# A change to a kernel

A Trainium2 kernel in raw Bass. Each change is traced through the code before it is run; then its result is given, and at the end why.

## The inputs

From the reference program:

~~~python
D_MODEL = 2048
BATCH = 1
SEQ = 256
DEPTH = 2
CHUNK = 64
N_MIXERS = 2
N_A = (DEPTH + N_MIXERS - 1) // N_MIXERS
N_B = DEPTH // N_MIXERS
A_HEADS = 16
A_HEAD_DIM = D_MODEL // A_HEADS
A_LEFT_CHUNKS = 8
A_PAD = A_LEFT_CHUNKS * CHUNK
A_BAND = (A_LEFT_CHUNKS + 1) * CHUNK
A_REL_CLIP = 128
B_HEADS = 8
B_QK_DIM = D_MODEL // (2 * B_HEADS)
B_V_DIM = 2 * B_QK_DIM
Q_BLOCK = 128
T5_BUCKETS = 32
T5_MAX_DIST = 128
D_FF = 4 * D_MODEL
EPS = 1e-6
NEG_INF = -1e30
kernel_name = "hybrid_chunkband_diffattn_sqrelu_trunk"
_drawn_inputs = setup_inputs
def setup_inputs(seed: int = 0) -> dict:
    key = jax.random.key(seed)
    ks = jax.random.split(key, 12)
    f32 = jnp.float32
    x = jax.random.normal(ks[0], (BATCH, SEQ, D_MODEL), f32)
    norm_g = 1.0 + 0.05 * jax.random.normal(ks[1], (DEPTH, 4, D_MODEL), f32)
    a_w_qkv = jax.random.normal(ks[2], (N_A, D_MODEL, 3 * D_MODEL), f32) * D_MODEL ** -0.5
    a_w_o = jax.random.normal(ks[3], (N_A, D_MODEL, D_MODEL), f32) * D_MODEL ** -0.5
    a_rel_bias = 0.5 * jax.random.normal(ks[4], (N_A, 2 * A_REL_CLIP + 1, A_HEADS), f32)
    b_w_qkv = jax.random.normal(ks[5], (N_B, D_MODEL, 3 * D_MODEL), f32) * D_MODEL ** -0.5
    b_w_o = jax.random.normal(ks[6], (N_B, D_MODEL, D_MODEL), f32) * D_MODEL ** -0.5
    b_lambda = 0.1 * jax.random.normal(ks[7], (N_B, 4, B_QK_DIM), f32)
    b_subln_g = 1.0 + 0.05 * jax.random.normal(ks[8], (N_B, B_V_DIM), f32)
    t5_bias = 0.5 * jax.random.normal(ks[9], (T5_BUCKETS, B_HEADS), f32)
    w_up = jax.random.normal(ks[10], (DEPTH, D_MODEL, D_FF), f32) * D_MODEL ** -0.5
    w_down = jax.random.normal(ks[11], (DEPTH, D_FF, D_MODEL), f32) * D_FF ** -0.5
    return {"x": x, "norm_g": norm_g, "a_w_qkv": a_w_qkv, "a_w_o": a_w_o,
            "a_rel_bias": a_rel_bias, "b_w_qkv": b_w_qkv, "b_w_o": b_w_o,
            "b_lambda": b_lambda, "b_subln_g": b_subln_g, "t5_bias": t5_bias,
            "w_up": w_up, "w_down": w_down}
def setup_inputs(seed=0):
    import zlib
    import numpy as np
    out = dict(_drawn_inputs(seed))
    spreads = {}
    factors = {}
    for name, (base, spread) in spreads.items():
        noise = np.random.default_rng([zlib.crc32(name.encode()), seed]).standard_normal(out[name].shape)
        drawn = base * np.exp(spread * noise) if base else spread * noise
        out[name] = jnp.asarray(drawn.astype(out[name].dtype))
    for name, factor in factors.items():
        out[name] = (out[name] * factor).astype(out[name].dtype)
    return out
~~~

## The kernel

This version passes the check below. Parts that the changes do not touch are left out, as marked.

~~~python
from contextlib import ExitStack
import math
import numpy as np
import concourse.bass as bass
from concourse import mybir
F32 = mybir.dt.float32
F32R = mybir.dt.float32r
ALU = mybir.AluOpType
ACT = mybir.ActivationFunctionType
AX_X = mybir.AxisListType.X
MULT, ADD, SUB, MAX = ALU.mult, ALU.add, ALU.subtract, ALU.max
P = 128
# ... lines 13 to 16 left out
NB = 512
SUBS = 8
SLOTS = 4
def t5_runs(buckets, lo, hi):
    half = buckets // 2
# ... lines 22 to 36 left out
def trunk_kernel(nc, x, norm_g, a_w_qkv, a_w_o, a_rel_bias, b_w_qkv, b_w_o, b_lambda,
                 b_subln_g, t5_bias, w_up, w_down, out):
    _, SEQ, D = x.shape
    DEPTH = norm_g.shape[0]
    F = w_up.shape[2]
    C = D // P
    T = SEQ // P
# ... lines 44 to 47 left out
    VB = b_subln_g.shape[1]
    GROUPS = F // D
    SCALE = float(P) ** -0.5
    LAMBDA_INIT = 0.8 - 0.6 * math.exp(-0.3 * 1)
    REL = SEQ + P - 1
    assert (D, SEQ, T, C, DEPTH) == (2048, 256, 2, 16, 2) and A_HEADS == 16 and B_HEADS == 8 and VB == 256
    LOGW = SEQ + P
    QH = NB // P
    QUADS = D // NB
    BQ = QH // 2
    O = 3 * QUADS
    MLP = O + 4
    PER_LAYER = MLP + 8 * GROUPS
# ... lines 61 to 73 stand in the diff
            return ctx.enter_context(nc.sbuf_tensor(name, shape, dt))
        def sem(name):
            return ctx.enter_context(nc.semaphore(name))
        raw = sb("raw", [P, SLOTS, 4, NB])
        w_hi = sb("w_hi", [P, SLOTS, 2, NB], F32R)
        w_lo = sb("w_lo", [P, SLOTS, 2, NB], F32R)
        h = sb("h", [P, T, D])
        xT = sb("xT", [P, C, 2, SEQ], F32R)
        xT_hi, xT_lo = xT[:, :, 0, :], xT[:, :, 1, :]
        oh_hi = sb("oh_hi", [P, C, SEQ], F32R)
        oh_lo = sb("oh_lo", [P, C, SEQ], F32R)
        with (nc.sbuf_tensor("qT", [P, QH, SEQ], F32) as qT,
              nc.sbuf_tensor("kT", [P, QH, SEQ], F32) as kT,
              nc.sbuf_tensor("v", [P, T, NB], F32) as v,
              nc.sbuf_tensor("s_sb", [P, 2, LOGW], F32) as s_sb,
              nc.sbuf_tensor("p_sb", [P, QH, LOGW], F32) as p_sb,
              nc.sbuf_tensor("ojunk", [P, T, VB], F32) as ojunk,
              nc.sbuf_tensor("on_sb", [P, T, VB], F32) as on_sb):
            pass
        y = sb("y", [P, T, D])
# ... lines 94 to 96 left out
        ybank = [rl[:, 2 * t:2 * t + 2, :].rearrange("p a b -> p (a b)") for t in range(T)]
# ... lines 98 to 100 left out
        gain = sb("gain", [P, D])
        gcol = sb("gcol", [P, 2 * DEPTH, C])
# ... lines 103 to 115 left out
        ssy = sb("ssy", [P, T, 4])
        ssh = sb("ssh", [P, T, BLOCKS])
        ss = sb("ss", [P, T])
        var = sb("var", [P, T])
        rstd = sb("rstd", [P, T])
        rpre = sb("rpre", [P, T])
        rq = sb("rq", [P, T])
# ... lines 123 to 127 left out
        banks = ctx.enter_context(nc.psum_tensor("banks", [P, 8, NB], F32))
        PS = [banks[:, n, :] for n in range(8)]
        TURN = PS[4:8]
        e_dram = [nc.dram_tensor(f"e{n}_dram", [A_HEADS, P, REL + 1], F32, kind="Internal").ap() for n in range(2)]
        landed = [sem(f"raw_landed{n}") for n in range(SLOTS)]
        hi_done = sem("hi_done")
# ... lines 134 to 139 stand in the diff
        gcol_done = sem("gcol_done")
# ... lines 141 to 146 stand in the diff
        e_made = sem("e_made")
        e_stored = sem("e_stored")
        bias_landed = sem("bias_landed")
        bias_used = sem("bias_used")
        ident_done = sem("ident_done")
# ... lines 152 to 154 left out
        rstd_done = sem("rstd_done")
        h_done = sem("h_done")
# ... lines 157 to 166 left out
        hid_done = sem("hid_done")
# ... lines 168 to 177 left out
        pT_copied = sem("pT_copied")
# ... lines 179 to 183 left out
        o_split = sem("o_split")
# ... lines 185 to 187 left out
        out_done = sem("out_done")
# ... lines 189 to 192 left out
        up_w = [rows(w_up[n]) for n in range(DEPTH)]
        down_w = [rows(w_down[n]) for n in range(DEPTH)]
        def half_cols(t):
            return slice(0, SEQ) if t else slice(SEQ, LOGW)
        def at(plan, what, p):
            return [hd for hd, pos in enumerate(plan.get(what, [])) if pos == p]
        def plans(l):
            loop = dict(LOOP[l], L_BANK=(PS[6], PS[6] if l == 0 else PS[7]), T_BANK=PS[7] if l == 0 else PS[6],
                        O=PS[7], X_BANK=PS[6])
            end = dict(TAIL[l], L_BANK=(PS[6], PS[7]), T_BANK=PS[4], O=PS[5], X_BANK=PS[4])
# ... lines 203 to 209 left out
        def _(sp):
            def load(w, u, chunk, col, skip=0):
                for n in range(skip, SLOTS):
                    sp.wait_ge(lo_done, 8 * u + 2 * n + 2)
                    sp.dma_start(raw[:, n, :, :], w[:, bass.ds(chunk + 4 * n, 4), bass.ds(col, NB)]
                                 ).then_inc(landed[n], 16)
            for l in range(DEPTH):
# ... lines 217 to 222 stand in the diff
                    load(qkv_w[l], u0 + n, 0, n * D, skip=1 if l == n == 0 else 0)
                with sp.Fori(1, QUADS) as a:
                    for n in range(3):
                        load(qkv_w[l], u0 + 3 * a + n, 0, a * NB + n * D)
                for k in range(0, len(O_ORDER), 2):
                    n, s = O_ORDER[k]
                    slot = k // 2 % SLOTS
                    sp.wait_ge(lo_done, 8 * (u0 + O) + k + 2)
                    sp.dma_start(raw[:, slot, :, :], o_w[l][:, 2 * s:2 * s + 4, n * NB:(n + 1) * NB]
                                 ).then_inc(landed[slot], 16)
                with sp.Fori(0, GROUPS) as g:
                    with sp.Fori(0, 4) as i:
                        load(up_w[l], u0 + MLP + 8 * g + i, 0, g * D + i * NB)
# ... lines 236 to 244 stand in the diff
            def load_gain(n):
                if n:
                    pool.wait_ge(gain_used, 8 * n)
                pool.dma_start(gain[:, :], norm_g[n // 2, 1 + 2 * (n % 2), :].unsqueeze(0).to_broadcast([P, D])
                               ).then_inc(gain_landed, 16)
            def spread_bias(n, heads):
# ... lines 251 to 255 left out
                for hd in range(heads):
                    src = bass.AP(e_dram[n].tensor, hd * P * (REL + 1) + P - 1, [[REL, P], [1, SEQ]])
                    pool.dma_start(bias[:, hd, :], src).then_inc(bias_landed, 16)
# ... lines 259 to 299 left out
            power(7 + B_HEADS, rstd)
        @block.scalar
        def _(act):
            def split_hi(u, s, at_start=False):
                if at_start and s < 2:
                    act.wait_ge(landed[0] if s else w0_landed, 16)
                elif s % 2 == 0:
                    act.wait_ge(landed[s // 2], 16 * u + 16)
                act.wait_ge(sub_used, 8 * u + s + 1)
                act.activation(w_hi[:, s % SLOTS, :, :], raw[:, s // 2, 2 * (s % 2):2 * (s % 2) + 2, :],
                               ACT.Copy).then_inc(hi_done, 1)
            def split_ahead(u, p):
                split_hi(u + (p + AHEAD) // SUBS, (p + AHEAD) % SUBS)
            def unit_done(u):
                act.wait_ge(sub_used, 8 * u + 8 + SLOTS)
            def xT_split(n, q):
                if q == 0 and n == 0:
                    act.wait_ge(gcol_done, 1)
                act.wait_ge(tp_done, 8 * n + q + 1)
                for c in (2 * q, 2 * q + 1):
                    ins = act.activation(xT_hi[:, c, :], TURN[q % 4][:, (c % 2) * SEQ:(c % 2 + 1) * SEQ],
                                         ACT.Copy, scale=gcol[:, n, c:c + 1])
                ins.then_inc(xT_hi_done, 1)
# ... lines 323 to 329 stand in the diff
                for q in range(3):
                    xT_split(n, q)
            def entering(n, p):
                if 1 <= p <= 5:
                    xT_split(n, p + 2)
                if 1 <= p <= 4:
                    h_squares(n, p - 1)
            act.sem_inc(sub_used, SLOTS)
# ... lines 338 to 344 stand in the diff
                split_hi(0, q, at_start=True)
                xT_split(0, q)
            for l in range(DEPTH):
                u0 = l * PER_LAYER
                def attend_maps(plan, p, j0):
                    maps = 1 if l == 0 else 2
                    for hd in at(plan, "L", p):
                        for m in range(maps):
                            slot = maps * hd + m
                            act.wait_ge(max_done, j0 + slot + 1)
                            for t in range(T):
                                ins = act.activation(p_sb[:, slot, half_cols(t)], s_sb[:, slot % 2, half_cols(t)],
                                                     ACT.Exp, bias=nm[:, slot % 2, t:t + 1],
                                                     accum_out=rs[:, slot, t:t + 1])
                            ins.then_inc(probs_done, 1)
                def attend_heads(plan, p, n0, c0):
                    for hd in at(plan, "V", p):
                        n = n0 + hd
                        act.wait_ge(o_done, n + 1)
                        if l == 0:
                            act.activation(oh_hi[:, one(c0 + hd), :], plan["O"][:, 0:SEQ].unsqueeze(1), ACT.Copy
                                           ).then_inc(o_hi_done, 1)
                        else:
                            for t in range(T):
                                ins = act.activation(ojunk[:, t, :], plan["O"][:, t * VB:(t + 1) * VB], ACT.Square,
                                                     accum_out=ss[:, t:t + 1])
                            ins.then_inc(oss_done, 1)
                    for hd in at(plan, "X", p):
                        act.wait_ge(oT_done, n0 + hd + 1 - A_HEADS)
                        for e in range(VB // P):
                            ins = act.activation(oh_hi[:, one(c0 + 2 * hd + e), :],
                                                 plan["X_BANK"][:, e * SEQ:(e + 1) * SEQ].unsqueeze(1), ACT.Copy,
                                                 scale=gsubs[:, e:e + 1])
                        ins.then_inc(o_hi_done, 1)
# ... lines 379 to 382 left out
                def quad(a, attending):
                    u = u0 + 3 * a
                    for p in range(3 * SUBS):
# ... lines 386 to 391 left out
                        if p == Q_OUT:
                            unit_done(u)
                            if attending:
                                act.wait_ge(logits_done, A_HEADS * l + QH * a)
                            act.activation(qT[:, 0:2, :], PS[0][:, :].rearrange("p (a b) -> p a b", a=2), ACT.Copy
                                           ).then_inc(bank_free[0], 1)
                    unit_done(u + 2)
                    if not attending:
                        act.wait_ge(rstd_done, 1 + norms0)
                    act.activation(v[:, 0, :], PS[4][:, :], ACT.Copy, scale=rpre[:, 0:1]).then_inc(bank_free[0], 1)
# ... lines 402 to 405 left out
                    act.activation(lame[:, :], lamd[:, :], ACT.Exp).then_inc(lame_done, 1)
                quad(0, False)
                with act.Fori(1, QUADS) as a:
                    quad(a, True)
# ... lines 410 to 420 stand in the diff
                    if p < len(O_ORDER):
                        split_ahead(u0 + O, p)
                        attend_heads(end, p, heads0(l, QUADS - 1), QH * (QUADS - 1))
                        attend_maps(end, p, A_HEADS * l + QH * (QUADS - 1))
                enter(2 * l + 1)
                def up_out(g, n, p):
                    if p == 0:
                        unit_done(u0 + MLP + 8 * g + n)
                        b = 4 * (n % 2)
                        act.activation(cross[:, :, :], banks[:, b:b + 4, SEQ:NB], ACT.Copy).then_inc(cross_done, 1)
                    if p == 2:
                        act.wait_ge(relu_done, 4 * GROUPS * l + 4 * g + n + 1)
                        act.activation(oh_hi[:, 4 * n:4 * n + 4, :], rl[:, :, :], ACT.Square)
                        act.activation(sq[:, :, :], rl[:, :, :], ACT.Square).then_inc(sq_done, 1)
                def y_squares(n):
                    for t in range(T):
                        act.wait_ge(bank_free[t], u0 + PER_LAYER - 4 + n + 1 + 3)
                        if n:
                            act.wait_ge(y_squared, 16 * l + 8 + 2 * (n - 1) + t + 1)
                        act.activation(ybank[t], y[:, t, n * NB:(n + 1) * NB], ACT.Square,
                                       accum_out=ssy[:, t, n:n + 1]).then_inc(y_squared, 1)
                def group(g, first=False, last=False):
                    for n in range(8):
                        u = u0 + MLP + 8 * g + n
                        for p in range(SUBS):
                            if not last or l < DEPTH - 1 or n < 7 or p + AHEAD < SUBS:
                                split_ahead(u, p)
                            if first and n == 0:
                                entering(2 * l + 1, p)
                            if 1 <= n <= 4:
                                up_out(g, n - 1, p)
                            if last and n > 4 and p == 1:
                                y_squares(n - 5)
# ... lines 454 to 458 left out
                if l < DEPTH - 1:
                    enter(2 * l + 2)
        @block.vector
        def _(dve):
            steps = [0]
            def step(ins):
                ins.then_inc(order, 1)
# ... lines 466 to 469 left out
            def split_lo(u, s):
                dve.wait_ge(hi_done, 8 * u + s + 1)
                dve.tensor_tensor(w_lo[:, s % SLOTS, :, :], raw[:, s // 2, 2 * (s % 2):2 * (s % 2) + 2, :],
                                  w_hi[:, s % SLOTS, :, :].bitcast(F32), SUB).then_inc(lo_done, 1)
            def split_ahead(u, p):
                split_lo(u + (p + AHEAD) // SUBS, (p + AHEAD) % SUBS)
            def unit_done(u):
                dve.wait_ge(sub_used, 8 * u + 8 + SLOTS)
            def power(width, n):
                dve.tensor_scalar(var[:, :], ss[:, :], 1.0 / width, EPS, MULT, ADD).then_inc(var_done, 1)
                dve.wait_ge(rstd_done, n + 1)
# ... lines 481 to 491 stand in the diff
                        xT_lo[:, c, :], TURN[q % 4][:, (c % 2) * SEQ:(c % 2 + 1) * SEQ], gcol[:, n, c:c + 1],
                        xT_hi[:, c, :].bitcast(F32), MULT, SUB)
                ins.then_inc(xT_done, 1)
            def entering(n, p, last_block):
                if p == 0 and n:
                    update(n - 1, 3, last_block)
                if 1 <= p <= 5:
                    xT_split(n, p + 2)
                if p == 5:
                    dve.wait_ge(h_squared, 2 * BLOCKS * (n + 1))
                    after(step(dve.reduce_sum(ss[:, :], ssh[:, :, :], AX_X)))
                    power(D, norm_index(2 * n))
                    dve.tensor_scalar(rq[:, :], rpre[:, :], SCALE, None, MULT).then_inc(rq_done, 1)
            def spread_rstd(n):
                dve.wait_ge(rB_done, n + 1)
# ... lines 507 to 525 stand in the diff
                    update(n, k, last_block)
                if final:
                    update(n, 2, last_block)
                    update(n, 3, last_block)
                else:
                    xT_split(n + 1, 0)
                    update(n, 2, last_block)
                    xT_split(n + 1, 1)
                    xT_split(n + 1, 2)
            def y_end(t):
                return y[:, t, (BLOCKS - 1) * NB:D]
            def sq_end(t):
                return sbank[t]
# ... lines 539 to 544 stand in the diff
            for l in range(DEPTH):
                u0 = l * PER_LAYER
                maps = 1 if l == 0 else 2
                heads = A_HEADS if l == 0 else B_HEADS
                loop, end = plans(l)
                if l:
                    dve.wait_ge(misc_landed, 32)
                    for n in range(2):
                        ins = dve.tensor_tensor_reduce(out=lamj[:, n, :], in0=lam[:, 2 * n, :], in1=lam[:, 2 * n + 1, :],
                                                       scale=1.0, scalar=0.0, op0=MULT, op1=ADD,
                                                       accum_out=lamd[:, n:n + 1])
                    ins.then_inc(lam_done, 1)
                    step(dve.tensor_scalar(gsubs[:, :], gsub[:, :], 1.0 - LAMBDA_INIT, None, MULT))
                def soft_max(j, hd, slot, logits):
                    dve.wait_ge(logits_done, j + 1)
                    for t in (1, 0):
                        dve.scalar_tensor_tensor(s_sb[:, slot % 2, half_cols(t)], logits[:, half_cols(t)], rq[:, t:t + 1],
                                                 bias[:, one(hd), (1 - t) * P:SEQ], MULT, ADD
                                                 ).then_inc(biased, 1)
                    for n, t in enumerate((1, 0)):
                        dve.wait_ge(biased, 2 * j + n + 1)
                        ins = dve.reduce_max(mx[:, slot % 2, t:t + 1], s_sb[:, slot % 2, half_cols(t)], AX_X)
                    ins.then_inc(maxed, 1)
                    dve.wait_ge(maxed, j + 1)
                    dve.tensor_scalar(nm[:, slot % 2, :], mx[:, slot % 2, :], -1.0, None, MULT).then_inc(max_done, 1)
                def invert(j, slot):
                    dve.wait_ge(probs_done, j + 1)
                    dve.reciprocal(ri[:, slot, :], rs[:, slot, :]).then_inc(inverted, 1)
                    dve.wait_ge(inverted, j + 1)
                def normalise(j, slot, done):
                    invert(j, slot)
                    for t in range(T):
                        p = p_sb[:, slot, half_cols(t)]
                        ins = dve.tensor_scalar(p, p, ri[:, slot, t:t + 1], None, MULT)
                    ins.then_inc(done, 1)
                def attend(plan, p, j0, n0, b0, c0):
                    for hd in at(plan, "W", p):
                        n = n0 + hd - A_HEADS
                        dve.wait_ge(oss_done, n + 1)
                        dve.tensor_scalar(var[:, :], ss[:, :], 1.0 / VB, EPS, MULT, ADD).then_inc(var_done, 1)
                        dve.wait_ge(rstd_done, n + 6)
                        for t in range(T):
                            ins = dve.tensor_scalar(on_sb[:, t, :], plan["O"][:, t * VB:(t + 1) * VB],
                                                    rstd[:, t:t + 1], None, MULT)
                        ins.then_inc(on_done, 1)
                    for hd in at(plan, "V" if l == 0 else "X", p):
                        dve.wait_ge(o_hi_done, n0 + hd + 1)
                        if l == 0:
                            dve.tensor_tensor(oh_lo[:, one(c0 + hd), :], plan["O"][:, 0:SEQ].unsqueeze(1),
                                              oh_hi[:, one(c0 + hd), :].bitcast(F32), SUB).then_inc(o_split, 1)
                        else:
                            for e in range(VB // P):
                                c = one(c0 + 2 * hd + e)
                                dve.scalar_tensor_tensor(
                                    oh_lo[:, c, :], plan["X_BANK"][:, e * SEQ:(e + 1) * SEQ].unsqueeze(1),
                                    gsubs[:, e:e + 1], oh_hi[:, c, :].bitcast(F32), MULT, SUB).then_inc(o_split, 1)
                    for hd in at(plan, "N", p):
                        if l == 0:
                            normalise(j0 + hd, hd, attn_done)
                        else:
# ... lines 605 to 611 left out
                            for t in range(T):
                                p0, p1 = (p_sb[:, m, half_cols(t)] for m in (m0, m0 + 1))
                                ins = dve.scalar_tensor_tensor(p0, p1, ri[:, m0 + 1, t:t + 1], p0, MULT, ADD)
                            ins.then_inc(attn_done, 1)
                    for hd in at(plan, "L", p):
                        for m in range(maps):
                            slot = maps * hd + m
                            if plan is end and hd and l:
                                dve.wait_ge(probs_done, j0 + slot - 1)
                            soft_max(j0 + slot, b0 + hd, slot, plan["L_BANK"][slot % 2])
                def quad(a, attending):
                    u = u0 + 3 * a
                    for p in range(3 * SUBS):
# ... lines 625 to 632 left out
                        if p == Q_OUT:
                            unit_done(u)
                            if attending:
                                dve.wait_ge(logits_done, A_HEADS * l + QH * a)
                            dve.tensor_copy(qT[:, 2:4, :], PS[1][:, :].rearrange("p (a b) -> p a b", a=2)
                                            ).then_inc(bank_free[1], 1)
                        if p == K_OUT:
                            unit_done(u + 1)
                            dve.wait_ge(bank_free[0], u + 1 + 3)
                            for b in range(2):
                                dve.tensor_tensor(kT[:, 2 * b:2 * b + 2, :],
                                                  PS[2 + b][:, :].rearrange("p (a b) -> p a b", a=2),
                                                  rB[:, :].unsqueeze(1).to_broadcast([P, 2, SEQ]), MULT
                                                  ).then_inc(bank_free[b], 1)
                    unit_done(u + 2)
                    dve.tensor_scalar(v[:, 1, :], PS[5][:, :], rpre[:, 1:2], None, MULT).then_inc(bank_free[1], 1)
# ... lines 649 to 651 left out
                mask = step(dve.memset(bias[0:CHUNK, 0:heads, SEQ - CHUNK:SEQ], NEG_INF))
                after(mask)
                if l:
                    dve.wait_ge(lame_done, 1)
                    after(step(dve.tensor_tensor(neglam[:, :], lame[:, 1:2], lame[:, 0:1], SUB)))
# ... lines 657 to 676 stand in the diff
                                dve.sem_inc(bank_free[t], 1)
                    if p < len(O_ORDER):
# ... lines 679 to 685 stand in the diff
                        unit_done(u0 + MLP + 8 * g + n)
                        dve.wait_ge(cross_done, m + 1)
                        b = 4 * (n % 2)
                        dve.tensor_tensor(cross[:, :, :], banks[:, b:b + 4, 0:SEQ], cross[:, :, :], ADD
                                          ).then_inc(summed, 1)
                        dve.wait_ge(summed, m + 1)
                        for b in range(2):
                            dve.sem_inc(bank_free[b], 1)
                        dve.scalar_tensor_tensor(rl[:, :, :], cross[:, :, :], 0.0,
                                                 rB[:, :].unsqueeze(1).to_broadcast([P, 4, SEQ]), MAX, MULT
                                                 ).then_inc(relu_done, 1)
                    if p == 3:
                        dve.wait_ge(sq_done, m + 1)
# ... lines 699 to 707 stand in the diff
                        else:
                            dve.tensor_tensor(part, part, PS[2 * n + t], ADD).then_inc(bank_free[t], 1)
                def gained(n, dest, halves=range(T)):
                    for t in halves:
                        dve.tensor_tensor(dest(t), y[:, t, n * NB:(n + 1) * NB], gain[:, n * NB:(n + 1) * NB], MULT
                                          ).then_inc(gain_used, 1)
                def group(g, first=False, last=False):
                    for n in range(8):
                        u = u0 + MLP + 8 * g + n
                        for p in range(SUBS):
                            if not last or l < DEPTH - 1 or n < 7 or p + AHEAD < SUBS:
                                split_ahead(u, p)
                            if first and n == 0:
                                entering(2 * l + 1, p, y_end)
                            if 1 <= n <= 4:
                                up_out(g, n - 1, p)
                            if n > 4 and p == 0:
                                down_out(g, n - 5, first)
                            if last and n > 4 and p == 3:
                                if n == 5:
                                    dve.wait_ge(gain_landed, 16 * (2 * l + 2))
                                dve.wait_ge(y_squared, 16 * l + 8 + 2 * (n - 4))
# ... lines 730 to 736 stand in the diff
                group(GROUPS - 1, last=True)
                for t in range(T):
                    dve.wait_ge(bank_free[t], u0 + PER_LAYER + 3)
                post_norm(2 * l + 1, sq_end, l == DEPTH - 1, lambda t: gained(3, sq_end, (t,)))
        @block.tensor
        def _(pe):
            def take(u, s):
                pe.wait_ge(lo_done, 8 * u + s + 1 + SUBS)
            def turned(u, s, pair, ready, need):
                take(u, s)
                pe.wait_ge(ready, need)
                for c in (2 * s, 2 * s + 1):
                    for m in range(4):
                        acc = PS[2 * pair + m // 2][:, (m % 2) * SEQ:(m % 2 + 1) * SEQ]
                        hi = w_hi[:, s % SLOTS, c % 2, m * P:(m + 1) * P]
                        lo = w_lo[:, s % SLOTS, c % 2, m * P:(m + 1) * P]
                        pe.matmul(acc, hi, xT_hi[:, c, :], start=(c == 0 and m % 2 == 0), stop=False,
                                  skip_group_check=True)
                        pe.matmul(acc, hi, xT_lo[:, c, :], start=False, stop=False, skip_group_check=True)
                        ins = pe.matmul(acc, lo, xT_hi[:, c, :], start=False, stop=(c == C - 1),
                                        skip_group_check=True)
                ins.then_inc(sub_used, 1)
            def turned_wide(u, s, k, ready, need):
                take(u, s)
                pe.wait_ge(ready, need)
                for c in (2 * s, 2 * s + 1):
                    for m in range(4):
                        hi = w_hi[:, s % SLOTS, c % 2, m * P:(m + 1) * P]
                        lo = w_lo[:, s % SLOTS, c % 2, m * P:(m + 1) * P]
                        pe.matmul(PS[4 * k + m], hi, xT[:, c, :, :].rearrange("p a b -> p (a b)"), start=(c == 0),
                                  stop=False, skip_group_check=True)
# ... lines 768 to 792 stand in the diff
                    pe.wait_ge(xT_done, 8 * n + q - 3)
                for c in (2 * q, 2 * q + 1):
                    for t in range(T):
                        at_col = (c % 2) * SEQ + t * P
                        ins = pe.transpose(TURN[q % 4][:, at_col:at_col + P], h[:, t, c * P:(c + 1) * P], ident[:, :])
                ins.then_inc(tp_done, 1)
            def entering(n, p):
                for q in range(3) if p == 0 else [p + 2] if p <= 5 else []:
                    turn_h(n, q)
                if p == 7:
                    pe.wait_ge(rstd_done, norms[n] + 1)
                    pe.wait_ge(xT_done, 8 * (n + 1))
                    for t in range(T):
                        ins = pe.matmul(TURN[3][:, t * P:(t + 1) * P], rpre[:, t:t + 1].to_broadcast([P, P]),
                                        ident[:, :], start=True, stop=True)
                    ins.then_inc(rB_done, 1)
# ... lines 809 to 811 left out
            for n in range(2 * DEPTH):
                ins = pe.transpose(PS[3][:, n * C:(n + 1) * C], g_rows[:, n, :], ident[0:C, 0:C])
            ins.then_inc(g_turned, 1)
            for l in range(DEPTH):
                u0 = l * PER_LAYER
                maps = 1 if l == 0 else 2
                loop, end = plans(l)
                def attend(plan, p, j0, n0, u_free):
                    drain = plan is end
                    for hd in at(plan, "X", p):
                        pe.wait_ge(on_done, n0 + hd + 1 - A_HEADS)
                        if drain:
                            pe.wait_ge(pT_copied, n0 + 2)
                            if hd:
                                pe.wait_ge(o_split, A_HEADS + 2 * (n0 + hd - A_HEADS) + 1)
                        for e in range(VB // P):
                            for t in range(T):
                                ins = pe.transpose(plan["X_BANK"][:, e * SEQ + t * P:e * SEQ + (t + 1) * P],
                                                   on_sb[:, t, e * P:(e + 1) * P], ident[:, :])
                        ins.then_inc(oT_done, 1)
                    for hd in at(plan, "V", p):
# ... lines 833 to 835 left out
                        pT, acc = pT_sb[:, hd % 2, :], plan["O"]
                        if l == 0:
                            if drain and hd:
                                pe.wait_ge(o_split, n0 + hd + 1)
                            cols = slice(hd * P, (hd + 1) * P)
# ... lines 841 to 843 left out
                        else:
                            if drain and hd:
                                pe.wait_ge(on_done, n0 + hd - A_HEADS)
                            cols = slice(hd * VB, (hd + 1) * VB)
# ... lines 848 to 851 left out
                    for hd in at(plan, "T", p):
# ... lines 853 to 857 left out
                        elif l == 0:
                            pe.wait_ge(o_split, n0 + hd + 1)
                        for to, src in ((0, SEQ), (P, 0), (2 * P, P)):
                            ins = pe.transpose(plan["T_BANK"][:, to:to + P], p_sb[:, maps * hd, src:src + P],
                                               ident[:, :])
                        ins.then_inc(pT_done, 1)
                    for hd in at(plan, "L", p):
                        if hd == 0:
                            banks_read(u_free - 1)
                        if hd == 0 if l == 0 else not drain or hd == 0:
                            pe.wait_ge(o_split, 1 + (n0 + hd if l == 0 else A_HEADS + 2 * (n0 + hd - A_HEADS)))
                        for m in range(maps):
                            slot = maps * hd + m
                            acc = plan["L_BANK"][slot % 2]
                            if drain and slot >= 2:
                                pe.wait_ge(max_done, j0 + slot - 1)
                            pe.matmul(acc[:, 0:SEQ], qT[:, slot, P:SEQ], kT[:, slot, :], start=True, stop=True)
                            pe.matmul(acc[:, SEQ:LOGW], qT[:, slot, 0:P], kT[:, slot, 0:P], start=True, stop=True
                                      ).then_inc(logits_done, 1)
                def quad(a, attending):
                    u = u0 + 3 * a
                    for p in range(3 * SUBS):
                        n, s = p // SUBS, p % SUBS
# ... lines 881 to 888 left out
                        else:
                            straight(u + n, s, n, xT_done, 16 * l + s + 1, xT_hi, xT_lo)
                quad(0, False)
                with pe.Fori(1, QUADS) as a:
                    quad(a, True)
                for p, (n, s) in enumerate(O_ORDER):
                    a = QUADS - 1
# ... lines 896 to 902 stand in the diff
                            entering(2 * l + 1, SUBS * enter + s)
                        if s == 0:
                            banks_read(u - 1)
# ... lines 906 to 926 stand in the diff
    import numpy as _np
    import concourse.bacc as _bacc
    from concourse import mybir as _mybir
    from concourse.bass_utils import run_bass_kernel_spmd as _run
# ... lines 931 to 941 left out
~~~

## The check

Each version is built for the chip and then run in the instruction-level simulator with its race detector on. The run must end, and the outputs must be finite and agree with the reference within bounds. A version can fail by a data race, a semaphore race, a deadlock, NaN or inf, wrong values, a read of memory that it has not written, or a refusal by the build. The simulator fills memory that was never written with NaN and refuses most reads of bytes that still belong to an earlier tile.

## Change 1, to the kernel above

~~~diff
--- before.py
+++ after.py
@@ -61,13 +61,14 @@
     LOOP = [dict(L=[0, 4, 8, 12], N=[1, 5, 9, 13], T=[3, 7, 11, 15], V=[5, 9, 13, 17]),
             dict(L=[0, 10], N=[2, 12], T=[4, 14], V=[6, 16], W=[7, 17], X=[9, 19])]
     TAIL = [dict(L=[0, 2, 5, 7], N=[1, 3, 6, 8], T=[3, 5, 8, 10], V=[5, 7, 10, 11]),
-            dict(L=[0, 3], N=[1, 5], T=[4, 7], V=[5, 8], W=[6, 9], X=[8, 11])]
+            dict(L=[0, 3], N=[1, 5], T=[4, 7], V=[6, 8], W=[7, 9], X=[9, 11])]
     O_ORDER = ([(0, s) for s in range(6)] + [(1, s) for s in range(6)] + [(0, 6), (0, 7), (1, 6), (1, 7)]
                + [(n, s) for n in (2, 3) for s in range(SUBS)])
     O_ENDS = [O_ORDER.index((n, SUBS - 1)) + 1 for n in range(4)]
     Q_OUT, K_OUT = 14, 16
     AHEAD = 3
     BLOCKS = D // NB
+    UPDATES = 2 * BLOCKS + 2
     ctx = ExitStack()
     with ctx:
         def sb(name, shape, dt=F32):
@@ -134,6 +135,7 @@
         lo_done = sem("lo_done")
         sub_used = sem("sub_used")
         bank_free = [sem("bank0_free"), sem("bank1_free")]
+        x_start_landed = sem("x_start_landed")
         x_landed = [sem(f"x{n}_landed") for n in range(BLOCKS)]
         g_landed = sem("g_landed")
         g_turned = sem("g_turned")
@@ -141,6 +143,7 @@
         w0_landed = sem("w0_landed")
         gain_landed = sem("gain_landed")
         gain_used = sem("gain_used")
+        half_taken = sem("half_taken")
         y_squared = sem("y_squared")
         misc_landed = sem("misc_landed")
         tab_landed = sem("tab_landed")
@@ -217,6 +220,9 @@
                 u0 = l * PER_LAYER
                 if l == 0:
                     for half, landing in enumerate((w0_landed, landed[0])):
+                        cols = slice(half * 2 * P, (half + 1) * 2 * P)
+                        sp.dma_start(h[:, :, cols], x[0, :, cols].rearrange("(t p) d -> p t d", p=P)
+                                     ).then_inc(x_landed[0] if half else x_start_landed, 16)
                         sp.dma_start(raw[:, 0, 2 * half:2 * half + 2, :], qkv_w[0][:, 2 * half:2 * half + 2, 0:NB]
                                      ).then_inc(landing, 16)
                 for n in range(3):
@@ -236,9 +242,10 @@
                     with sp.Fori(0, 4) as i:
                         load(down_w[l], u0 + MLP + 4 + 8 * g + i, g * C, i * NB)
             for n in range(BLOCKS):
-                sp.wait_ge(h_done, 2 * BLOCKS * (2 * DEPTH - 1) + 2 * n + 2)
-                sp.dma_start(out[0, :, n * NB:(n + 1) * NB].rearrange("(t p) d -> p t d", p=P),
-                             h[:, :, n * NB:(n + 1) * NB]).then_inc(out_done, 16)
+                for t0, t1 in ((0, T),) if n < BLOCKS - 1 else [(t, t + 1) for t in range(T)]:
+                    sp.wait_ge(h_done, UPDATES * (2 * DEPTH - 1) + 2 * n + t1 + 2)
+                    sp.dma_start(out[0, t0 * P:t1 * P, n * NB:(n + 1) * NB].rearrange("(t p) d -> p t d", p=P),
+                                 h[:, t0:t1, n * NB:(n + 1) * NB]).then_inc(out_done, 16)
             sp.wait_ge(out_done, 16 * BLOCKS)
         @block.gpsimd
         def _(pool):
@@ -323,7 +330,7 @@
             def h_squares(n, k):
                 for t in range(T):
                     if n:
-                        act.wait_ge(h_done, 2 * BLOCKS * (n - 1) + 2 * k + t + 1)
+                        act.wait_ge(h_done, UPDATES * (n - 1) + 2 * k + t + 3)
                     act.activation(y[:, t, k * NB:(k + 1) * NB], h[:, t, k * NB:(k + 1) * NB], ACT.Square,
                                    accum_out=ssh[:, t, k:k + 1]).then_inc(h_squared, 1)
             def enter(n):
@@ -338,7 +345,7 @@
             act.sem_inc(bank_free[0], 3)
             act.dma_start(g_rows, norm_g.rearrange("l (j k) (c p) -> k c (l j) p", k=2, p=P)[0]
                           ).then_inc(g_landed, 16)
-            for n in range(BLOCKS):
+            for n in range(1, BLOCKS):
                 act.dma_start(h[:, :, n * NB:(n + 1) * NB], x[0, :, n * NB:(n + 1) * NB].rearrange(
                     "(t p) d -> p t d", p=P)).then_inc(x_landed[n], 16)
             for q in range(3):
@@ -410,11 +417,14 @@
                 for p in range(len(O_ORDER) + 1):
                     for n in range(4):
                         if O_ENDS[n] == p:
-                            act.wait_ge(sub_used, 8 * (u0 + O) + p + SLOTS)
                             for t in range(T):
+                                if n == 3 and t == 0:
+                                    act.wait_ge(half_taken, 2 * l + 1)
+                                else:
+                                    act.wait_ge(sub_used, 8 * (u0 + O) + p + SLOTS)
                                 if n:
                                     act.wait_ge(y_squared, 16 * l + 2 * (n - 1) + t + 1)
-                                if t:
+                                if t and n < 3:
                                     act.wait_ge(gain_used, 16 * l + 2 * n + 1)
                                 act.activation(ybank[t], PS[2 * (n % 2) + t], ACT.Square, accum_out=ssy[:, t, n:n + 1]
                                                ).then_inc(y_squared, 1)
@@ -481,11 +491,6 @@
             def norm_index(n):
                 return n if n < 5 else n + B_HEADS
             def xT_split(n, q):
-                if q == 0 and n == 0:
-                    dve.wait_ge(g_turned, 1)
-                    dve.tensor_copy(gcol[:, :, :], PS[3][:, 0:2 * DEPTH * C].rearrange("p (n c) -> p n c", c=C)
-                                    ).then_inc(gcol_done, 1)
-                    dve.wait_ge(gcol_done, 1)
                 dve.wait_ge(xT_hi_done, 8 * n + q + 1)
                 for c in (2 * q, 2 * q + 1):
                     ins = dve.scalar_tensor_tensor(
@@ -507,19 +512,17 @@
                 dve.tensor_copy(rB[:, :], TURN[3][:, 0:SEQ]).then_inc(rB_copied, 1)
                 dve.wait_ge(rB_copied, n + 1)
             def update(n, k, last_block):
-                for t in range(T):
-                    cols = slice(k * NB, (k + 1) * NB)
-                    src = y[:, t, cols] if k < BLOCKS - 1 else last_block(t)
-                    dve.scalar_tensor_tensor(h[:, t, cols], src, rstd[:, t:t + 1], h[:, t, cols], MULT, ADD
-                                             ).then_inc(h_done, 1)
-            def post_norm(n, last_block, final=False, last_gained=None):
-                if last_gained:
-                    last_gained(0)
+                for c0, c1 in ((0, NB // 2), (NB // 2, NB)) if k == 0 else ((k * NB, (k + 1) * NB),):
+                    for t in range(T):
+                        src = y[:, t, c0:c1] if k < BLOCKS - 1 else last_block(t)
+                        dve.scalar_tensor_tensor(h[:, t, c0:c1], src, rstd[:, t:t + 1], h[:, t, c0:c1], MULT, ADD
+                                                 ).then_inc(h_done, 1)
+            def post_norm(n, last_block, final, last_gained):
+                last_gained(0)
                 dve.wait_ge(y_squared, 8 * (n + 1))
                 after(step(dve.reduce_sum(ss[:, :], ssy[:, :, :], AX_X)))
                 dve.tensor_scalar(var[:, :], ss[:, :], 1.0 / D, EPS, MULT, ADD).then_inc(var_done, 1)
-                if last_gained:
-                    last_gained(1)
+                last_gained(1)
                 dve.wait_ge(rstd_done, norm_index(2 * n + 1) + 1)
                 dve.wait_ge(gain_used, 8 * (n + 1))
                 for k in range(2):
@@ -539,6 +542,10 @@
             dve.sem_inc(lo_done, SUBS)
             dve.sem_inc(bank_free[1], 3)
             dve.sem_inc(o_split, 1)
+            dve.wait_ge(g_turned, 1)
+            dve.tensor_copy(gcol[:, :, :], PS[3][:, 0:2 * DEPTH * C].rearrange("p (n c) -> p n c", c=C)
+                            ).then_inc(gcol_done, 1)
+            dve.wait_ge(gcol_done, 1)
             for q in range(3):
                 split_lo(0, q)
                 xT_split(0, q)
@@ -657,20 +664,22 @@
                     after(step(dve.tensor_scalar(neglam[:, :], neglam[:, :], LAMBDA_INIT, None, SUB)))
                 with dve.Fori(1, QUADS) as a:
                     quad(a, True)
+                def o_gained(n, t):
+                    dve.tensor_tensor(y[:, t, n * NB:(n + 1) * NB], PS[2 * (n % 2) + t], gain[:, n * NB:(n + 1) * NB],
+                                      MULT).then_inc(gain_used, 1)
                 for p in range(len(O_ORDER) + 1):
                     if p == O_ENDS[0]:
                         if l == 0:
                             dve.wait_ge(max_done, A_HEADS)
                             dve.sem_inc(bias_used, 1)
                         dve.wait_ge(gain_landed, 16 * (2 * l + 1))
-                    for n in range(4):
+                    for n in range(3):
                         if O_ENDS[n] == p:
                             dve.wait_ge(sub_used, 8 * (u0 + O) + p + SLOTS)
                             for t in (1, 0):
                                 if t == 0:
                                     dve.wait_ge(y_squared, 16 * l + 2 * n + 1)
-                                dve.tensor_tensor(y[:, t, n * NB:(n + 1) * NB], PS[2 * (n % 2) + t],
-                                                  gain[:, n * NB:(n + 1) * NB], MULT).then_inc(gain_used, 1)
+                                o_gained(n, t)
                             for t in range(T):
                                 dve.wait_ge(gain_used, 16 * l + 2 * n + 2 - t)
                                 dve.wait_ge(y_squared, 16 * l + 2 * n + t + 1)
@@ -679,7 +688,12 @@
                         split_ahead(u0 + O, p)
                         a = QUADS - 1
                         attend(end, p, A_HEADS * l + QH * a, heads0(l, a), (QH // maps) * a, QH * a)
-                post_norm(2 * l, y_end)
+                def last_gained(t):
+                    dve.wait_ge(y_squared, 16 * l + 6 + t + 1)
+                    o_gained(3, t)
+                    dve.wait_ge(gain_used, 16 * l + 6 + t + 1)
+                    dve.sem_inc(bank_free[t], 1)
+                post_norm(2 * l, y_end, False, last_gained)
                 def up_out(g, n, p):
                     m = 4 * GROUPS * l + 4 * g + n
                     if p == 0:
@@ -699,9 +713,12 @@
                         c = slice(4 * n, 4 * n + 4)
                         dve.tensor_tensor(oh_lo[:, c, :], sq[:, :, :], oh_hi[:, c, :].bitcast(F32), SUB
                                           ).then_inc(hid_done, 1)
-                def down_out(g, n, first):
-                    unit_done(u0 + MLP + 8 * g + 4 + n)
+                def down_out(g, n, first, last=False):
                     for t in range(T):
+                        if last and t == 0:
+                            dve.wait_ge(half_taken, 2 * l + 2)
+                        else:
+                            unit_done(u0 + MLP + 8 * g + 4 + n)
                         part = y[:, t, n * NB:(n + 1) * NB]
                         if first:
                             dve.tensor_copy(part, PS[2 * n + t]).then_inc(bank_free[t], 1)
@@ -730,7 +747,7 @@
                                 gained(n - 5, lambda t: y[:, t, (n - 5) * NB:(n - 4) * NB])
                         if first and n == 0:
                             spread_rstd(2 * l + 1)
-                    down_out(g, 3, first)
+                    down_out(g, 3, first, last)
                 group(0, first=True)
                 with dve.Fori(1, GROUPS - 1) as g:
                     group(g)
@@ -768,25 +785,29 @@
                         ins = pe.matmul(PS[4 * k + m][:, 0:SEQ], lo, xT_hi[:, c, :], start=False, stop=(c == C - 1),
                                         skip_group_check=True)
                 ins.then_inc(sub_used, 1)
-            def straight(u, s, pair, ready, need, hi, lo, turn=None):
+            def straight(u, s, pair, ready, need, hi, lo, turn=None, last=False):
                 slot = (s if turn is None else turn) % SLOTS
                 take(u, s if turn is None else turn)
                 pe.wait_ge(ready, need)
-                for c in (2 * s, 2 * s + 1):
-                    for t in range(T):
-                        acc = PS[2 * pair + t][:, :]
-                        tok = slice(t * P, (t + 1) * P)
-                        pe.matmul(acc, hi[:, c, tok], w_hi[:, slot, c % 2, :], start=(c == 0), stop=False)
-                        pe.matmul(acc, hi[:, c, tok], w_lo[:, slot, c % 2, :], start=False, stop=False)
-                        ins = pe.matmul(acc, lo[:, c, tok], w_hi[:, slot, c % 2, :], start=False,
-                                        stop=(c == C - 1))
+                chunks = (2 * s, 2 * s + 1)
+                for c, t in [(c, t) for t in range(T) for c in chunks] if last else [
+                        (c, t) for c in chunks for t in range(T)]:
+                    acc = PS[2 * pair + t][:, :]
+                    tok = slice(t * P, (t + 1) * P)
+                    pe.matmul(acc, hi[:, c, tok], w_hi[:, slot, c % 2, :], start=(c == 0), stop=False)
+                    pe.matmul(acc, hi[:, c, tok], w_lo[:, slot, c % 2, :], start=False, stop=False)
+                    ins = pe.matmul(acc, lo[:, c, tok], w_hi[:, slot, c % 2, :], start=False, stop=(c == C - 1))
+                    if last and (c, t) == (C - 1, 0):
+                        ins.then_inc(half_taken, 1)
                 ins.then_inc(sub_used, 1)
             def banks_read(n):
                 for b in range(2):
                     pe.wait_ge(bank_free[b], n + 3)
             def turn_h(n, q):
                 if n:
-                    pe.wait_ge(h_done, 2 * BLOCKS * (n - 1) + 2 * (q // 2) + 2)
+                    pe.wait_ge(h_done, UPDATES * (n - 1) + (2 * (q // 2) + 4 if q else 2))
+                elif q < 2:
+                    pe.wait_ge(x_landed[0] if q else x_start_landed, 16)
                 elif q % 2 == 0:
                     pe.wait_ge(x_landed[q // 2], 16)
                 if q >= 4:
@@ -896,7 +917,8 @@
                     attend(end, p, A_HEADS * l + QH * a, heads0(l, a), u0 + O)
                     if s == 0:
                         banks_read(u0 + O + n - (2 if n < 2 else 1))
-                    straight(u0 + O, s, n % 2, o_split, 16 * l + 2 * s + 3, oh_hi, oh_lo, turn=p)
+                    straight(u0 + O, s, n % 2, o_split, 16 * l + 2 * s + 3, oh_hi, oh_lo, turn=p,
+                             last=p == len(O_ORDER) - 1)
                 def up_unit(u, k, enter=None):
                     for s in range(SUBS):
                         if enter is not None:
@@ -906,21 +928,25 @@
                             if enter:
                                 pe.wait_ge(rB_copied, 2 * l + 2)
                         turned_wide(u, s, k, xT_done, 16 * l + 8 + s + 1)
-                def downs(g):
+                def downs(g, last=False):
                     for n in range(4):
                         u = u0 + MLP + 8 * g + 4 + n
                         for s in range(SUBS):
                             if s == 0:
                                 banks_read(u - 1)
-                            straight(u, s, n, hid_done, 4 * GROUPS * l + 4 * g + s // 2 + 1, oh_hi, oh_lo)
+                            straight(u, s, n, hid_done, 4 * GROUPS * l + 4 * g + s // 2 + 1, oh_hi, oh_lo,
+                                     last=last and (n, s) == (3, SUBS - 1))
                 for n in range(4):
                     up_unit(u0 + MLP + n, n % 2, n if n < 2 else None)
                 downs(0)
-                with pe.Fori(1, GROUPS) as g:
+                def group(g, last=False):
                     with pe.Fori(0, 2) as i:
                         for k in range(2):
                             up_unit(u0 + MLP + 8 * g + 2 * i + k, k)
-                    downs(g)
+                    downs(g, last)
+                with pe.Fori(1, GROUPS - 1) as g:
+                    group(g)
+                group(GROUPS - 1, last=True)
 _INS = ["x", "norm_g", "a_w_qkv", "a_w_o", "a_rel_bias", "b_w_qkv", "b_w_o", "b_lambda", "b_subln_g", "t5_bias",
         "w_up", "w_down"]
 def kernel(**inputs):
~~~

### Trace

1. Hunks in order.
 - `TAIL[1]`: head 0's V, W, X go from 5, 6, 8 to 6, 7, 9 (PS[4], PS[5], `on_sb`). `UPDATES = 10`.
 - New semaphores `x_start_landed` and `half_taken`.
 - SP: two loads of `h` columns 0:256 and 256:512.
 - Output: the last block is stored in two DMAs on `out_done`; `h_done` counts are rebased.
 - ACT: `h_squares` counts; x loads start at n=1; the squares of O block 3 wait on `half_taken`.
 - DVE: the `gcol` copy is hoisted; `update` splits block 0; `post_norm` always takes `last_gained`; O block 3's gain moves into it; `down_out` waits on `half_taken` for t=0.
 - PE: `straight(last=)`; `turn_h` waits; the last group is peeled.

2. x loads. Pair q covers columns 256q to 256q+255. `pe.wait_ge(x_landed[0] if q else x_start_landed, 16)` gives q=0 the first half and q=1 the second; q=2, 4, 6 wait for blocks 1, 2, 3. Who covers `h_squares(0, k)`, which has no wait for n=0? At p=k+1 ACT first runs `xT_split(0, k+3)`, which waits on `tp_done` for that pair. For k=0 that is q=3, past q=0 and q=1. For k=3 that is q=6, past block 3. Closed.

3. `h_done`. Block 0 increments in the order half 0 t0, half 0 t1, half 1 t0, half 1 t1, for a count of 4; blocks 1 to 3 bring it to 6, 8, 10, which is UPDATES. PE waits: q=0 needs 2, q=1 needs 4, q=2 needs 6, q=6 needs 10. ACT: `2 * k + t + 3` gives 3 and 4 for k=0, and 10 for k=3, t=1. Output: `2 * n + t1 + 2` gives 4 for n=0, and 9 and 10 for the two halves of n=3. All agree.

4. `gcol`. DVE now waits `g_turned` before `split_lo(0, 0)`. The producers are the ACT DMA into `g_rows` and the PE transposes into PS[3]. Neither visible producer needs DVE's split, and the copy still ends before DVE goes on through `dve.wait_ge(gcol_done, 1)`. Lines 809 to 811 are left out; nothing printed makes a cycle.

5. `half_taken`. For `last`, pairs run (14,0), (15,0), (14,1), (15,1). The increment sits on the third matmul of (15,0), the last write to the t=0 bank. In O that is PS[2], with p=31 and n%2=1. ACT squares PS[2] while PE still writes PS[3]; these are different banks, and the Trainium skill's PSUM page gives collisions per bank and quadrant. DVE's `last_gained(0)` waits `y_squared` 16l+7, after ACT's read of PS[2]; `last_gained(1)` waits 16l+8. `gain_used` is 6 after three blocks, then 7 and 8. `bank_free` still gets one increment per bank.
 In the MLP the last `downs` uses PS[6] and PS[7]; `down_out(g, 3, first, last)` reads PS[6] after 2l+2 and PS[7] after `unit_done`. The counts 1, 2, 3, 4 over two layers match. Closed. The peeled PE group is g=3, with the Fori covering 1 and 2, so the units match.

6. Tail of layer 1, schedule by position. After: L=[0,3], N=[1,5], T=[4,7], V=[6,8], W=[7,9], X=[9,11]. At p=7 DVE does W for head 0 and writes `on_sb`. At p=8 PE does V for head 1, after waiting `on_done` for head 0, so PS[5] is free. At p=9 PE does X for head 0: `pe.wait_ge(on_done, n0 + hd + 1 - A_HEADS)` and `pT_copied`, then transposes `on_sb[:, t, e * P:(e + 1) * P]`. PS[4] was last written by T for head 1 at p=7, and the `pT_copied, n0 + 2` wait covers it. No deadlock: DVE's W at 7 needs ACT's V at 6 and PE's V at 6, both earlier.

7. `on_sb` has no head dimension: `[P, T, VB]`. Who orders head 1's W write behind head 0's X read? DVE's `attend` runs W before X at one position. At p=9 it does W for head 1 first:
 `dve.wait_ge(oss_done, n + 1)`, then `rstd_done, n + 6`, then `dve.tensor_scalar(on_sb[:, t, :], ...)`.
 Only afterwards does it do X for head 0, whose `dve.wait_ge(o_hi_done, n0 + hd + 1)` would imply `oT_done` for head 0.
 Before the change X for head 0 stood at 8 and W for head 1 at 9, so DVE met that `o_hi_done` wait first and the overwrite was ordered. Now the order inside p=9 is inverted.

8. Does any other wait supply that order? `oss_done` for head 1 comes from ACT's V at p=8, which waits `o_done` from PE's V at p=8. PE's X for head 0 comes later, at p=9. `rstd_done` follows DVE's own `var_done`.
 `split_ahead(u0 + O, 9)` is `split_lo` of s=12: `hi_done` 8u+13, from ACT after `sub_used` 8u+13. With the initial 4, that means subs 0 to 8 are taken. PE takes sub 8 at p=8, again before X at p=9. ACT's X for head 0 at p=9 also follows its s=12 split, so it adds nothing. The `on_done` wait of X for head 0 asks only for head 0's count, and it stays satisfied after head 1's write.
 So the PE read of `on_sb` and the DVE write of head 1 are unordered. Engines synchronise only through semaphores, as the Trainium skill's architecture page says. This is a write-after-read race, and wrong transposes too if DVE gets ahead.

9. Does the steady loop share it? LOOP[1] keeps W=[7,17] and X=[9,19], so head 0's X on DVE precedes head 1's W. Only the tail is hit. Layer 0 has no W.

10. Output semaphore. The stores are three plus two, so `out_done` reaches 80, while `sp.wait_ge(out_done, 16 * BLOCKS)` still waits 64. Different DMAs' partial increments can meet 64 with the last store still in flight; the Trainium skill's DMA page warns about DMAs sharing one semaphore. This is a second fault, of the semaphore kind, at the very end.

11. Ranking. The `on_sb` conflict occurs in layer 1's O projection, well before the final stores, and no schedule has an ordering edge for it. The short `out_done` count would come afterwards. The forecast is a data race on `on_sb` between PE's transpose for head 0 and DVE's normalisation for head 1, with the semaphore fault second.

Verdict before the run: it fails with a data race (chance of passing: 4 in 100).

### Result

The version failed with a data race.

~~~text
RaceCondition: Single-core race (core 0)
WRITE(on_sb) without proper synchronization with prior op READ(on_sb) which is PE instruction #8239, but this WRITE is only synchronized with PE instructions through #8238.
Prior Instruction I-12187 :  PE Matmult wait:S[pT_copied]>=24 out=[dt.float32@banks_set+2048:[[4096, 128], [1, 128]]] in=[dt.float32@ident_set:[[128, 128], [1, 128]], dt.float32@on_sb_set:[[512, 128], [1, 128]]] start_tensor_calc=True stop_tensor_calc=True is_transpose=True tile_size=(128, 128) tile_position=(0, 0) 
Current Instruction I-5310 : DVE TensorScalarPtr wait:S[rstd_done]>=13 out=[dt.float32@on_sb_set:[[512, 128], [1, 256]]] in=[dt.float32@banks_set+2560:[[4096, 128], [1, 256]], dt.float32@rstd_set:[[2, 128], [1, 1]]] op0=AluOpType.mult reverse0=False op1=AluOpType.bypass reverse1=False apply_transpose=False is_tensor_scalar_addr=False is_scalar_tensor_tensor=False is_tensor_tensor_scan=False negate_second_output=False 
~~~

## Trying a fix

Steps 7 and 8 found it: PE's read #8239 of `on_sb` (`pT_copied` 24) is head 0's X; DVE's write (`rstd_done` 13) is head 1's W, covered only through #8238. W must follow DVE's X for head 0. Step 10's `out_done` total of 80 needs mending too.

~~~diff
--- before.py
+++ after.py
@@ -62,5 +62,5 @@
             dict(L=[0, 10], N=[2, 12], T=[4, 14], V=[6, 16], W=[7, 17], X=[9, 19])]
     TAIL = [dict(L=[0, 2, 5, 7], N=[1, 3, 6, 8], T=[3, 5, 8, 10], V=[5, 7, 10, 11]),
-            dict(L=[0, 3], N=[1, 5], T=[4, 7], V=[6, 8], W=[7, 9], X=[9, 11])]
+            dict(L=[0, 3], N=[1, 5], T=[4, 7], V=[6, 8], W=[7, 10], X=[9, 11])]
     O_ORDER = ([(0, s) for s in range(6)] + [(1, s) for s in range(6)] + [(0, 6), (0, 7), (1, 6), (1, 7)]
                + [(n, s) for n in (2, 3) for s in range(SUBS)])
@@ -247,5 +247,5 @@
                     sp.dma_start(out[0, t0 * P:t1 * P, n * NB:(n + 1) * NB].rearrange("(t p) d -> p t d", p=P),
                                  h[:, t0:t1, n * NB:(n + 1) * NB]).then_inc(out_done, 16)
-            sp.wait_ge(out_done, 16 * BLOCKS)
+            sp.wait_ge(out_done, 16 * (BLOCKS + 1))
         @block.gpsimd
         def _(pool):
~~~

At position 9 DVE waits for head 0's `o_hi_done`, which follows `oT_done`, so W at position 10 writes `on_sb` after PE's reads. PE needs head 1's `on_done` only at 11, so no cycle appears. The wait for 80 covers all five stores. The remaining risk is a fault hidden in the split `h_done` counts or `half_taken`, or in a left-out wait; the counts printed agree. Chance of passing: 87 in 100.

The patched version passed the check.

The run confirms that the two hunks together pass; the `out_done` hunk was not tested alone, and the patched version was not run on a chip. The patch cures the race by placing the needed wait before the write. The write itself has to follow only PE's reads; DVE's X for head 0 is where this schedule already has a wait that implies them. The patch keeps every move of the change and moves the second head's W, which the change had left at 9, to 10, one position before its X. `X=[8, 11]` with `W=[7, 9]` would also put DVE's wait before the write; it was not run.

## Why change 1 failed

The deciding rule is that engines synchronise only through semaphores, so the order of positions in a table gives no order between PE and DVE. Before the change, X of the first head stood at 8 and W of the second at 9, so DVE met the `o_hi_done` wait first. The change moved that X to 9, where DVE's `attend` runs W before X, so the write to `on_sb` came before the wait that ordered it behind PE's reads.

The second fault is the final wait: only the full increment of a DMA shows that its data has landed, so a wait that is to cover all the stores on one shared semaphore must ask for the sum of their increments.

On a chip. The unpatched version has the same hazard, and PE could transpose the wrong head's data (not run).

The trace in hindsight. The forecast was right. Step 7 decided it, by finding W before X at p=9 on a single-slot `on_sb`; step 8 then ruled out the other waits.

Step 4 rested on left-out lines for the `g_turned` path. The patched version keeps that hoist and passes, which settles it in the simulator.

The second fault of step 10 is genuine in the code: three stores plus two, at 16 each, make 80, against a wait of 64. No run reported it; the failing run ended on the race. The patched version waits `16 * (BLOCKS + 1)`, which is 80.

To carry over. When the positions in a schedule table move, check for each single-slot buffer that the writing engine meets a wait that implies the previous head's read before it makes the next head's write. Where the two fall on the same position, follow the order of the branches inside it on the writing engine. When one store is split into two, recount the final semaphore wait.
